# A change to a kernel

A Trainium2 kernel in raw Bass. Each change is traced through the code before it is run; then its result is given, and at the end why.

## The inputs

From the reference program:

~~~python
D_MODEL = 1024
BATCH = 1
SEQ = 512
DEPTH = 1
DEC_BATCH = 8
DEC_SEQ = 4
PAST_LEN = 4096
PAGE_SIZE = 128
ML_HEADS = 4
ML_DK = 128
ML_DV = 128
GLA_HEADS = 4
GLA_DK = 64
GLA_DV = 128
GLA_RANK = 16
GLA_TAU = 16.0
MIX_WIDTH = ML_HEADS * ML_DV + GLA_HEADS * GLA_DV
CHUNK = 64
N_MEM = 256
XA_HEADS = 4
XA_DH = D_MODEL // XA_HEADS
D_FF = 2816
EPS = 1e-6
IN_SIZES = (ML_HEADS * ML_DK, ML_HEADS * ML_DK, ML_HEADS * ML_DV, ML_HEADS, ML_HEADS, ML_HEADS * ML_DV,
            GLA_HEADS * GLA_DK, GLA_HEADS * GLA_DK, GLA_HEADS * GLA_DV, GLA_RANK, GLA_HEADS * GLA_DV)
D_IN = sum(IN_SIZES)
kernel_name = 'hymba_mlstm_gla_macaron_memxattn_step'
~~~

The reference program's inputs, by name, type and shape:

~~~text
x_prompt: float32 [1, 512, 1024]
x_sample: float32 [8, 4, 1024]
mem_prompt: float32 [1, 256, 1024]
cache_mem_k: float32 [1, 8, 256, 4, 256]
cache_mem_v: float32 [1, 8, 256, 4, 256]
state_mlstm_c: float32 [1, 8, 4, 128, 128]
state_mlstm_n: float32 [1, 8, 4, 128]
state_mlstm_m: float32 [1, 8, 4]
state_gla_s: float32 [1, 8, 4, 64, 128]
ffn1_norm_g: float32 [1, 1024]
ffn1_w_gate: float32 [1, 1024, 2816]
ffn1_w_up: float32 [1, 1024, 2816]
ffn1_w_down: float32 [1, 2816, 1024]
mix_norm_g: float32 [1, 1024]
w_in: float32 [1, 1024, 3608]
mlstm_b_i: float32 [1, 4]
mlstm_b_f: float32 [1, 4]
mlstm_out_g: float32 [1, 512]
gla_w_a2: float32 [1, 16, 256]
gla_b_a: float32 [1, 256]
gla_out_g: float32 [1, 512]
w_out: float32 [1, 1024, 1024]
xattn_norm_g: float32 [1, 1024]
mem_norm_g: float32 [1, 1024]
xattn_w_q: float32 [1, 1024, 1024]
xattn_w_k: float32 [1, 1024, 1024]
xattn_w_v: float32 [1, 1024, 1024]
xattn_w_o: float32 [1, 1024, 1024]
ffn2_norm_g: float32 [1, 1024]
ffn2_w_gate: float32 [1, 1024, 2816]
ffn2_w_up: float32 [1, 1024, 2816]
ffn2_w_down: float32 [1, 2816, 1024]
final_norm_g: float32 [1024]
~~~

## The kernel

This version passes the check below. Parts that the changes do not touch are left out, as marked.

~~~python
import concourse.bass as bass
from concourse import mybir
from contextlib import ExitStack
D = 1024
ND = D // 128
TP, B, TS = 512, 8, 4
NS = B * TS
T = TP + NS
HT = T // 2
FF = 2816
NF = FF // 128
H, DK, DV, GK = 4, 128, 128, 64
# ... lines 13 to 17 left out
LEVELS = 6
TAU = 16.0
Z_GA, Z_GATE, Z_GQ, Z_GK, Z_GV, Z_MQ, Z_MK, Z_MV, Z_MO, Z_GG, NZ = 0, 1, 2, 4, 6, 10, 14, 18, 22, 26, 30
COL_MQ, COL_MI, COL_MF, COL_MO, COL_GQ, COL_GA, COL_GG = 0, 1536, 1540, 1544, 2056, 3080, 3096
C_ID, C_ONE, C_LEVEL, C_CAUSAL = 0, 128, 256, 256 + (LEVELS + 1) * 64
# ... lines 23 to 33 stand in the diff
F32, F32R = mybir.dt.float32, mybir.dt.float32r
ALU, ACT, AX = mybir.AluOpType, mybir.ActivationFunctionType, mybir.AxisListType
def build(nc, a, o):
    ctx = ExitStack()
    with ctx:
        sems = {}
        def sem(name):
            if name not in sems:
                sems[name] = ctx.enter_context(nc.semaphore(name))
            return sems[name]
# ... lines 44 to 50 left out
        def at(name, shape, offset, dt=F32):
            size = 4
            for n in shape[1:]:
                size *= n
            assert offset + size <= END, name
            return nc.alloc_sbuf_tensor_at(name, shape, dt, offset=offset), (offset + size + 31) // 32 * 32
# ... lines 57 to 77 left out
        const, p = at("const", [128, N_CONST], p)
# ... lines 79 to 93 left out
        a2w, p = at("a2w", [RANK, H * GK], p)
        gate_b, p = at("gate_b", [64, 1], p)
        m0, p = at("m0", [H, B], p)
        scan_in, p = at("scan_in", [H, 3, B, TS + 1], p)
        s_lv, p = at("s_lv", [128, 2, 2, 2, NS], p)
        cols, p = at("cols", [128, NC, 3, H], p)
        il, p = at("il", [128, H, NC], p)
        q_pitch, s_pitch = NS + TS, 2 * NS + TS
# ... lines 102 to 107 stand in the diff
        gain_rows, p = at("gain_rows", [N_GAIN, 128], p)
        x_junk, p = at("x_junk", [128, D], p)
        assert p <= AT_W
        z, p = at("z", [128, NZ, T], AT_H)
        rows, p = at("rows", [H, 8, T], p)
# ... lines 113 to 145 left out
        v_s, kw_s, gk_s, gv_s = v1_tok[:, 0, :], kw_tok[:, 0, :], gk_tok[:, 0, :], gv_tok[:, 0, :]
# ... lines 147 to 199 left out
        ps = ctx.enter_context(nc.psum_tensor("ps", [128, 8, 512], F32))
# ... lines 201 to 204 left out
        S_SCORES = [9] + [k + 2 for k in S_DIFF]
        S_SUM = S_SCORES[-1] + 1
        S_IN, S_OUT, S_ROWS = S_SUM + 1, S_SUM + 2, S_SUM + 3
        ident = const[:, C_ID:C_ID + 128]
# ... lines 209 to 218 stand in the diff
            q = 2 * (buf % 4)
            return ps[:, q:q + 2, 0:HT]
        def k_bank(n):
            return ps[:, 4 + n % 3, :].rearrange("p (k m) -> p k m", k=2)
# ... lines 223 to 226 left out
        def by_head(bank, n=L):
# ... lines 228 to 268 left out
        def _(sp):
            raw_ready = [sem(f"raw_ready{n}") for n in range(4)]
            lo_done = sem("lo_done")
            sp.dma_start(const[:, 0:C_LEVEL], a["consts"][:, 0:C_LEVEL]).then_inc(sem("const_in"), 16)
# ... lines 273 to 319 left out
        def _(pool):
            steps = [0]
            def link(ins):
                steps[0] += 1
                ins.then_inc(sem("pool_chain"), 1)
                pool.wait_ge(sem("pool_chain"), steps[0])
            pool.wait_ge(sem("x_in3"), 16)
            pool.dma_start(const[:, C_LEVEL:], a["consts"][:, C_LEVEL:]).then_inc(sem("small_in"), 16)
# ... lines 328 to 428 left out
        def _(act):
# ... lines 430 to 432 left out
            def link(ins):
                steps[0] += 1
                ins.then_inc(sem("act_chain"), 1)
                act.wait_ge(sem("act_chain"), steps[0])
# ... lines 437 to 446 left out
            def norm_inverse(g, buf):
                act.preload_act_table_set(LOG_EXP)
                act.wait_ge(sem("norm_mm"), g + 1)
                act.activation(halves(sig[0][:, :]), pair(buf), ACT.Ln, bias=EPS, scale=1.0 / D).then_inc(evac, 1)
                act.wait_ge(evac, buf + 1)
                act.activation(rinv[:, :], sig[0][:, :], ACT.Exp, scale=-0.5).then_inc(sem("norm_inv"), 1)
# ... lines 453 to 541 left out
            def kv_evac(n):
# ... lines 543 to 546 left out
                act.activation(dst[:, 1, cols], ps[:, q + 1, :], ACT.Copy, scale=mem_r[:, 0, 1:2]).then_inc(evac, 1)
# ... lines 548 to 555 left out
            def level_exp(n):
                act.wait_ge(sem("lv_diff"), n)
                link(act.activation(lv_e[:, :, :], lv_e[:, :, :], ACT.Abs))
                act.activation(lv_e[:, :, :], lv_e[:, :, :], ACT.Exp, scale=-1.0 / TAU).then_inc(sem("lv_exp"), 1)
# ... lines 560 to 563 left out
            for k in range(NZ):
                split(U_IN + k + 2)
                if k == S_DECAY:
                    act.wait_ge(sem("y_decay"), 1)
                    link(act.activation(lv_e[:, :, :], decay[:, :, :], ACT.Abs))
                    link(act.activation(lv_e[:, :, :], lv_e[:, :, :], ACT.Exp, scale=-1.0))
# ... lines 570 to 572 left out
                if k == S_SUM:
                    act.wait_ge(sem("lv_qk"), LEVELS + 1)
                    act.activation(lv_e[:, :, :], decay[:, :, :], ACT.Exp, scale=1.0 / TAU).then_inc(sem("in_exp"), 1)
                if k == S_IN:
                    act.wait_ge(sem("in_diff"), 1)
                    act.activation(lv_e[:, :, :], lv_e[:, :, :], ACT.Exp, scale=1.0 / TAU).then_inc(sem("in_exp"), 1)
                if k == S_IN:
                    act.wait_ge(sem("y_rows"), 1)
                    link(act.activation(rows[:, R_T, :], rows[:, R_W, :], ACT.Abs))
                    link(act.activation(rows[:, R_T, :], rows[:, R_T, :], ACT.Exp, scale=-1.0))
                    act.activation(rows[:, R_T, :], rows[:, R_T, :], ACT.Ln, bias=1.0).then_inc(sem("log_rows"), 1)
                if k == S_ROWS:
                    act.wait_ge(sem("rows_made"), 1)
                    for dst, src, scale in ((R_WI, R_WI, 1.0), (R_EM, R_M, -1.0), (R_WL, R_WL, 1.0)):
                        act.activation(rows[:, dst, :], rows[:, src, :], ACT.Exp, scale=scale)\
# ... lines 588 to 601 left out
            def key_tokens(c):
# ... lines 603 to 605 left out
                for h in range(H):
                    ins = act.activation(kw_tok[:, h, :], ps[:, 4, h * DK:(h + 1) * DK], ACT.Copy,
                                         scale=cols[:, c, 1, h:h + 1])
# ... lines 609 to 626 left out
            def chunk_scales(c):
                act.wait_ge(sem("ssr_done"), c + 1)
                link(act.activation(rstd[:, :], ss8[:, :], ACT.Ln, bias=EPS, scale=1.0 / DV))
                act.activation(rstd[:, :], rstd[:, :], ACT.Exp, scale=-0.5).then_inc(sem("rstd_done"), 1)
                act.wait_ge(sem("rstd_done"), c + 1)
                for h in range(H):
                    ins = act.activation(y_tok[:, H + h, :], ps[:, 2, h * DV:(h + 1) * DV], ACT.Copy,
                                         scale=rstd[:, H + h:H + h + 1])
# ... lines 635 to 637 left out
                act.activation(y_hi[:, :, c * L:(c + 1) * L], y_raw[:, :, :], ACT.Copy).then_inc(sem("ym_hi"), 1)
            def sample_copies():
                act.wait_ge(sem("tok_mm"), 1)
                act.activation(v_s[:, 0:DV], ps[:, 6, 128:256], ACT.Copy).then_inc(sem("v_done"), 1)
# ... lines 642 to 648 stand in the diff
                act.wait_ge(sem("cols_made"), 2)
                act.activation(kw_s, ps[:, 6, 0:DK], ACT.Copy, scale=scol[:, 3:4]).then_inc(sem("kw_done"), 1)
            weights_exp(0)
            key_tokens(0)
# ... lines 653 to 668 left out
            link(act.activation(rstd[:, 0:2], ss8[:, 0:2], ACT.Ln, bias=EPS, scale=1.0 / DV))
            act.activation(rstd[:, 0:2], rstd[:, 0:2], ACT.Exp, scale=-0.5).then_inc(sem("rstd_done"), 1)
            act.wait_ge(sem("rstd_done"), NC + 1)
            act.activation(y_tok[:, 1, :], ps[:, 4, 0:DV], ACT.Copy, scale=rstd[:, 1:2]).then_inc(sem("y_gla"), 1)
# ... lines 673 to 696 left out
            def exp_rows(n_mx, heads, scores, dst):
                for h in range(heads):
                    ins = act.activation(dst(h), scores(h), ACT.Exp, bias=xmx[:, h:h + 1], scale=1.0 / 16,
# ... lines 700 to 755 left out
        def _(dve):
            pe_unit, evac = sem("pe_unit"), sem("evac")
            steps = [0]
            def link(ins):
                steps[0] += 1
                ins.then_inc(sem("dve_chain"), 1)
                dve.wait_ge(sem("dve_chain"), steps[0])
# ... lines 763 to 766 left out
            def add_square(r):
# ... lines 768 to 771 left out
                else:
                    dve.wait_ge(sem("acc_done"), r)
                    dve.tensor_tensor(acc[:, :], acc[:, :], sq[r % 2][:, :], ALU.add).then_inc(sem("acc_done"), 1)
# ... lines 775 to 829 left out
            def add_block(d, buf, scale):
                dve.scalar_tensor_tensor(out=halves(x[:, d, :].rearrange("p a t -> p (a t)")), in0=pair(buf),
                                         scalar=scale, in1=halves(x[:, d, :].rearrange("p a t -> p (a t)")),
                                         op0=ALU.mult, op1=ALU.add).then_inc(evac, 1)
# ... lines 834 to 837 left out
            def ffn_down(u0, b0, r0, g, gain):
                for k in range(24):
                    if k % 3 == 2:
                        d = k // 3
                        dve.wait_ge(pe_unit, u0 + k + 1)
                        add_block(slice(d, d + 1), b0 + d, 0.5)
# ... lines 844 to 848 left out
            def residual(u0, bufs, r0, g, gain, beside):
                for k in range(ND):
                    dve.wait_ge(pe_unit, u0 + k + 1)
                    add_block(slice(k, k + 1), bufs[k], 1.0)
# ... lines 853 to 872 left out
            def row(r, lo=0, hi=T):
# ... lines 874 to 878 left out
            def make_decay():
# ... lines 880 to 882 left out
                for n in range(2):
                    ins = dve.tensor_tensor_scan(decay[:, n, :], restart, lv_e[:, n, :], 0.0, ALU.mult, ALU.add)
                link(ins)
            def level_diff(n):
                half = 1 << (n - 1)
                if n >= 2:
                    dve.wait_ge(sem("lv_qk"), n - 1)
                if half <= 16:
                    dst = lv_e[:, :, :].rearrange("p f t -> p (f t)").rearrange("p (b t) -> p b t", t=2 * half)
                    src = decay[:, :, :].rearrange("p f t -> p (f t)").rearrange("p (b t) -> p b t", t=2 * half)
                    dve.tensor_tensor(dst, src, src[:, :, half - 1:half].broadcast_to(list(src.shape)),
                                      ALU.subtract).then_inc(sem("lv_diff"), 1)
                else:
                    dst = lv_e[:, :, 0:TP].rearrange("p f (b t) -> p f b t", t=2 * half)
                    src = decay[:, :, 0:TP].rearrange("p f (b t) -> p f b t", t=2 * half)
                    dve.tensor_tensor(dst, src, src[:, :, :, half - 1:half].broadcast_to(list(src.shape)),
                                      ALU.subtract).then_inc(sem("lv_diff"), 1)
            def level_qk(n):
# ... lines 901 to 906 left out
                dve.tensor_tensor(lv_qk[n % 2][:, :, :].rearrange("p (a f) t -> p a f t", a=2),
                                  z[:, Z_GQ:Z_GQ + 4, 0:TP].rearrange("p (a f) t -> p a f t", a=2),
                                  lv_e[:, :, 0:TP].unsqueeze(1).broadcast_to([128, 2, 2, TP]), ALU.mult)\
                   .then_inc(sem("lv_qk"), 1)
            def level_masked(m):
# ... lines 912 to 917 left out
                mask = level_mask(m).bitcast(mybir.dt.uint32).unsqueeze(1).unsqueeze(1)
                dve.copy_predicated(lv_acc[:, :, :, :].rearrange("p c (k r) t -> p r (c k) t", r=2),
                                    mask.broadcast_to([128, 2, 2 * NC, 64]),
                                    ps[:, bank:bank + 2, :].rearrange("p r (q t) -> p r q t", t=64))\
                   .then_inc(sem("lv_masked"), 1)
            def level_sum():
                dve.wait_ge(sem("lv_masked"), LEVELS + 1)
                dve.wait_ge(sem("zeros_set"), 1)
                for lo in (0, 64):
                    dve.tensor_scalar(gla_a[lo:lo + 64, :, :, lo:lo + 64], lv_acc[lo:lo + 64, :, :, :],
                                      GK ** -0.5, None, ALU.mult)
                dve.wait_ge(sem("lv_mm"), LEVELS + 2)
                m = LEVELS + 1
                for r in range(2):
                    ins = dve.tensor_scalar(gla_a[0:64, :, r::2, 64:128],
                                            ps[0:64, 4 + 2 * (m % 2) + r, :].rearrange("p (c k t) -> p c k t", c=NC, k=2),
# ... lines 934 to 944 stand in the diff
                dve.scalar_tensor_tensor(out=z[:, Z_GQ:Z_GQ + 2, :], in0=z[:, Z_GQ:Z_GQ + 2, :],
                                         scalar=GK ** -0.5, in1=lv_e[:, :, :], op0=ALU.mult, op1=ALU.mult)
                dve.tensor_copy(e_last[:, :, 0:NC], lv_e[:, :, L - 1:TP:L])
                link(dve.tensor_copy(e_last[:, :, NC:NC + B], lv_e[:, :, TP + TS - 1:T:TS]))
                for n in range(2):
                    src = decay[:, n, 0:TP].rearrange("p (c t) -> p c t", c=NC)
                    dve.tensor_tensor(lv_e[:, n, 0:TP].rearrange("p (c t) -> p c t", c=NC),
                                      src[:, :, L - 1:L].broadcast_to([128, NC, L]), src, ALU.subtract)
                    src = decay[:, n, TP:T].rearrange("p (b t) -> p b t", b=B)
                    ins = dve.tensor_tensor(lv_e[:, n, TP:T].rearrange("p (b t) -> p b t", b=B),
                                            src[:, :, TS - 1:TS].broadcast_to([128, B, TS]), src, ALU.subtract)
# ... lines 956 to 960 left out
            def make_rows():
                dve.wait_ge(sem("log_rows"), 1)
                link(dve.scalar_tensor_tensor(out=row(R_W), in0=row(R_W), scalar=0.0, in1=row(R_T), op0=ALU.min,
                                              op1=ALU.subtract))
                dve.tensor_tensor_scan(row(R_B), restart[0:H, :], row(R_W), 0.0, ALU.mult, ALU.add)
                dve.tensor_tensor_scan(row(R_M, 0, TP), row(R_W, 0, TP), row(R_U, 0, TP), 0.0, ALU.add, ALU.max)
                dve.memset(scan_in[:, 0, :, 0:1], -3.0e38)
                dve.tensor_copy(scan_in[:, 1, :, 0:1], m0[:, :].unsqueeze(2))
                dve.tensor_copy(scan_in[:, 0, :, 1:], by_seq(R_W))
                dve.memset(row(R_WI, 0, L), 0.0)
                link(dve.tensor_copy(scan_in[:, 1, :, 1:], by_seq(R_U)))
                link(dve.tensor_tensor_scan(scan_in[:, 2, :, :].rearrange("p b t -> p (b t)"),
                                            scan_in[:, 0, :, :].rearrange("p b t -> p (b t)"),
                                            scan_in[:, 1, :, :].rearrange("p b t -> p (b t)"), 0.0, ALU.add, ALU.max))
                link(dve.tensor_copy(by_seq(R_M), scan_in[:, 2, :, 1:]))
            def make_weight_rows():
                dve.tensor_tensor(row(R_U), row(R_U), row(R_B), ALU.subtract)
                dve.tensor_tensor(row(R_W), row(R_B), row(R_M), ALU.subtract)
                dve.tensor_copy(by_chunk(R_WI)[:, 1:NC, :],
                                by_chunk(R_M)[:, 0:NC - 1, L - 1:L].broadcast_to([H, NC - 1, L]))
                link(dve.tensor_copy(by_seq(R_WI), m0[:, :].unsqueeze(2).broadcast_to([H, B, TS])))
                dve.tensor_tensor(row(R_WI), row(R_WI), row(R_W), ALU.add)
                dve.tensor_tensor(by_chunk(R_WL), by_chunk(R_U), by_chunk(R_W)[:, :, L - 1:L].broadcast_to([H, NC, L]),
                                  ALU.add)
                dve.tensor_tensor(by_seq(R_WL), by_seq(R_U), by_seq(R_W)[:, :, TS - 1:TS].broadcast_to([H, B, TS]),
                                  ALU.add).then_inc(sem("rows_made"), 1)
# ... lines 987 to 991 left out
            for k in range(NZ):
                dve.wait_ge(pe_unit, U_IN + k + 1)
                dve.tensor_tensor(halves(z[:, k, :]), pair(B_IN + k if k < Z_GV else k % 2), halves(rinv[:, :]),
                                  ALU.mult).then_inc(evac, 1)
                split(U_IN + k + 2)
# ... lines 997 to 1006 stand in the diff
                    level_diff(S_DIFF.index(k) + 1)
                if k in S_QK:
                    level_masked(S_QK.index(k))
                    level_qk(S_QK.index(k) + 1)
                if k == S_SUM:
                    level_sum()
                if k == S_IN:
                    into_chunk()
                    dve.tensor_scalar(row(R_U), z[0:H, Z_GATE, :], gate_b[0:H, 0:1], None, ALU.add)
                    dve.tensor_scalar(row(R_W), z[32:32 + H, Z_GATE, :], gate_b[32:32 + H, 0:1], None, ALU.add)\
# ... lines 1017 to 1022 left out
                if k == S_ROWS + 2:
# ... lines 1024 to 1030 left out
                    for mask in (causal, s_causal):
                        link(dve.tensor_scalar(mask, mask, -1.0, 1.0e30, ALU.add, ALU.mult))
# ... lines 1033 to 1038 left out
            def chunk_weights(c):
                dve.wait_ge(sem("w_mm"), c + 1)
                if c:
                    dve.wait_ge(sem("p_done"), c)
                for h in range(H):
                    ins = dve.scalar_tensor_tensor(out=ew[:, h, :], in0=ps[:, 6, h * L:(h + 1) * L],
                                                   scalar=cols[:, c, 0, h:h + 1], in1=causal, op0=ALU.add, op1=ALU.min)
# ... lines 1046 to 1050 left out
            def chunk_products(c):
                dve.wait_ge(sem("w_exp"), c + 1)
                dve.wait_ge(sem("qk_mm"), c + 1)
                dve.scalar_tensor_tensor(out=pw[:, :, :], in0=by_head(3), scalar=DK ** -0.5, in1=ew[:, :, :],
                                         op0=ALU.mult, op1=ALU.mult).then_inc(sem("p_done"), 1)
# ... lines 1056 to 1069 left out
            def state_mlstm(c):
                dve.wait_ge(sem("cn_mm"), c + 1)
                if c:
                    dve.wait_ge(sem("cn_done"), c)
                    for h in range(H):
                        ins = dve.scalar_tensor_tensor(out=cn_st[:, h, :], in0=cn_st[:, h, :], scalar=il[:, h, c:c + 1],
                                                       in1=sums(3)[:, h // 2, h % 2, :], op0=ALU.mult, op1=ALU.add)
# ... lines 1077 to 1079 left out
            def state_gla(c):
# ... lines 1081 to 1083 left out
                for h in range(H):
                    r = 64 * (h % 2)
                    new = ps[r:r + 64, 5, h * DV:(h + 1) * DV]
                    if c:
                        ins = dve.scalar_tensor_tensor(out=s_st[r:r + 64, h, :], in0=s_st[r:r + 64, h, :],
                                                       scalar=e_last[r:r + 64, h // 2, c:c + 1], in1=new,
                                                       op0=ALU.mult, op1=ALU.add)
# ... lines 1091 to 1114 left out
            def sample_rows():
                dve.wait_ge(sem("zeros_set"), 6)
                for pr in range(2):
                    for r in range(2):
                        ins = dve.tensor_copy(s_row[pr][64 * r:64 * r + 64, :].rearrange("p (b x) -> p b x", b=B)
                                              [:, :, NS * r:NS * r + TS],
                                              z[64 * r:64 * r + 64, Z_GQ + pr, TP:T].rearrange("p (b t) -> p b t", b=B))
                ins.then_inc(sem("rows_filled"), 1)
            def sample_stats():
# ... lines 1124 to 1128 left out
                dve.scalar_tensor_tensor(out=ew_s, in0=ps[:, 7, 0:NS], scalar=scol[:, 0:1], in1=s_causal, op0=ALU.add,
# ... lines 1130 to 1132 left out
                dve.tensor_copy(il_s, ps[:, 7, 128:128 + H * NS].rearrange("p (h b t) -> p h b t", h=H, b=B)[:, :, :, TS - 1])
# ... lines 1134 to 1137 left out
                dve.tensor_copy(q_row[:, :, 0:last].rearrange("p h (b x) -> p h b x", x=q_pitch)[:, :, :, 0:TS],
                                q_in_s[:, :, 0:NS - TS].rearrange("p h (b t) -> p h b t", t=TS))
                dve.tensor_copy(q_row[:, :, last:last + TS], q_in_s[:, :, NS - TS:NS]).then_inc(sem("rows_filled"), 1)
                dve.tensor_tensor(s_qn.rearrange("p h (b t) -> p h b t", b=B),
                                  q_in_s.rearrange("p h (b t) -> p h b t", b=B),
                                  s_n[:, :, :].rearrange("p b h -> p h b").unsqueeze(3).broadcast_to([128, H, B, TS]),
                                  ALU.mult).then_inc(sem("qn_done"), 1)
            def sample_products():
                dve.wait_ge(sem("w_exp"), NC + 1)
# ... lines 1147 to 1153 stand in the diff
                                  own.unsqueeze(2).broadcast_to([128, B, DV]), ALU.mult).then_inc(sem("v_own"), 1)
            dve.memset(v1_tok[:, :, DV:DV + 1], 1.0).then_inc(sem("tok_set"), 1)
            chunk_weights(0)
            chunk_products(0)
# ... lines 1158 to 1194 left out
            dve.wait_ge(sem("n_mm"), 1)
            link(dve.tensor_tensor(s_n2[:, :, :], s_n[:, :, :], il_s.rearrange("p h b -> p b h"), ALU.mult))
            dve.tensor_tensor(s_n2[:, :, :].rearrange("p b h -> p h b"),
                              ps[:, 6, 0:H * B].rearrange("p (h b) -> p h b", h=H),
                              s_n2[:, :, :].rearrange("p b h -> p h b"), ALU.add).then_inc(sem("n_new"), 1)
# ... lines 1200 to 1205 left out
            dve.wait_ge(sem("n_mm"), 2)
# ... lines 1207 to 1209 left out
            def state_update(n):
# ... lines 1211 to 1217 left out
                scaled = dve.tensor_tensor(st, st, keep.unsqueeze(3).broadcast_to([128, 2, 4, DV]), ALU.mult)
# ... lines 1219 to 1226 left out
                dve.tensor_tensor(st, ps[:, q:q + 2, :], st, ALU.add).then_inc(evac, 1)
# ... lines 1228 to 1341 left out
        def _(pe):
            pe_unit, evac, lo_done = sem("pe_unit"), sem("evac"), sem("lo_done")
            def mm(out, lhsT, rhs, start=True, stop=True):
                return pe.matmul(out, lhsT, rhs, start=start, stop=stop)
            pe.wait_ge(sem("const_in"), 16)
            for c in range(NC):
                if c == 3:
                    pe.wait_ge(sem("x_act"), 1)
                    pe.wait_ge(sem("xs_in"), 16)
                    for d in range(ND):
                        pe.transpose(ps[:, 0, NS * d:NS * d + NS], xs_nat[:, d * 128:d * 128 + 128], const[0:NS, 0:NS])
                    pe.wait_ge(sem("gains_in"), 16 * 9)
                    pe.transpose(ps[:, 0, 256:256 + N_GAIN], gain_rows[:, :], const[0:N_GAIN, 0:N_GAIN])\
                      .then_inc(sem("gain_mm"), 1)
                pe.wait_ge(sem(f"x_in{c}"), 16)
                for d in range(ND):
                    ins = pe.transpose(ps[:, 2 * c + d // 4, 128 * (d % 4):128 * (d % 4) + 128],
                                       xp_nat[:, c, d * 128:d * 128 + 128], ident)
                ins.then_inc(sem("xT_mm"), 1)
            def norm(g, buf):
# ... lines 1362 to 1367 left out
                mm(pair(buf)[:, 0, :], ones, acc[:, 0:HT])
                mm(pair(buf)[:, 1, :], ones, acc[:, HT:T]).then_inc(sem("norm_mm"), 1)
            def unit(u, buf, hi, lo, k0, nk, first, last, only=None, made=None, base_=0, half_=None):
                for j in (range(nk) if only is None else (only,)):
                    wh = w_hi[u % 2][:, 128 * j:128 * j + 128]
                    wl = w_lo[u % 2][:, 128 * j:128 * j + 128]
                    for n, (w, m) in enumerate(((wh, hi), (wl, hi), (wh, lo))):
                        if made is not None and n in (0, 2):
                            pe.wait_ge(made[n // 2], base_ + j + 1)
                        for half in (range(2) if half_ is None else (half_,)):
                            ins = mm(ps[:, 2 * (buf % 4) + half, 0:HT], w, m[:, k0 + j, half * HT:(half + 1) * HT],
# ... lines 1379 to 1425 left out
            def decay_product():
                pe.wait_ge(evac, B_IN + Z_GV)
                pe.wait_ge(sem("small_in"), 16 * 6)
                for n in range(2):
# ... lines 1430 to 1435 stand in the diff
                    q_, k_ = z[:, Z_GQ:Z_GQ + 2, :], z[:, Z_GK:Z_GK + 2, :]
                    pe.wait_ge(evac, B_IN + Z_GV)
                    pe.wait_ge(sem("y_decay"), 1)
                else:
# ... lines 1440 to 1443 left out
                for c in range(NC):
                    for pr in range(2):
                        at_ = (c * 2 + pr) * 64
                        for j in range(2 if n <= LEVELS else 1):
                            for r in range(2):
                                rr = slice(64 * r, 64 * r + 64)
                                bank = 4 + 2 * (n % 2) + r
                                tt = slice(c * L + 64 * j, c * L + 64 * j + 64)
                                if n <= LEVELS:
                                    ins = mm(ps[64 * j:64 * j + 64, bank, at_:at_ + 64], k_[rr, pr, tt],
                                             q_[rr, pr, tt])
                                else:
                                    ins = mm(ps[0:64, bank, at_:at_ + 64], k_[rr, pr, tt],
                                             q_[rr, pr, c * L + 64:c * L + 128])
                if n == LEVELS + 1:
                    pe.wait_ge(sem("lv_masked"), n)
                    for m in range(3):
                        for h in range(H):
                            rr, pr = slice(64 * (h % 2), 64 * (h % 2) + 64), h // 2
                            k_ = s_lv[rr, m - 1, 1, pr, :] if m else z[rr, Z_GK + pr, TP:T]
                            q_ = s_lv[rr, m - 1, 0, pr, :] if m else z[rr, Z_GQ + pr, TP:T]
                            ins = mm(ps[NS * h:NS * h + NS, 4, NS * m:NS * m + NS], k_, q_)
                ins.then_inc(sem("lv_mm"), 1)
            for k in range(2, NZ):
# ... lines 1468 to 1474 left out
                if k == S_ROWS + 1:
                    pe.wait_ge(sem("rows_exp"), 3)
                    pe.wait_ge(sem("levels_done"), 1)
                    for c in range(NC):
                        for m, r in enumerate((R_U, R_WL, R_EM)):
                            at_ = 12 * c + 4 * m
                            pe.transpose(ps[:, 6, at_:at_ + H], rows[:, r, c * L:(c + 1) * L], const[0:H, 0:H])
                    for h in range(H):
                        ins = mm(ps[:, 6, 64 + NC * h:64 + NC * (h + 1)], sel[:, h, :], rows[:, R_WI, L - 1:TP:L])
                    ins.then_inc(sem("cols_mm"), 1)
            def spread(bank, r, tt, n):
                for h in range(H):
                    ins = mm(ps[:, bank, h * n:h * n + n], sel[:, h, :], rows[:, r, tt])
                return ins
            def to_tokens(bank, zb, blocks_, tt, n):
                for h in range(blocks_):
                    ins = pe.transpose(ps[0:n, bank, h * 128:h * 128 + 128], z[:, zb + h, tt], ident)
                return ins
            def weights(c):
                tt = slice(c * L, (c + 1) * L)
# ... lines 1495 to 1500 left out
            def scores_and_keys(c):
                tt = slice(c * L, (c + 1) * L)
                if c:
                    pe.wait_ge(sem("cn_done"), c)
                for h in range(H):
                    ins = mm(ps[:, 3, h * L:(h + 1) * L], z[:, Z_MK + h, tt], z[:, Z_MQ + h, tt])
                ins.then_inc(sem("qk_mm"), 1)
                to_tokens(4, Z_MK, 4, tt, L).then_inc(sem("k_mm"), 1)
            def values(c):
                tt = slice(c * L, (c + 1) * L)
# ... lines 1511 to 1518 left out
            def outputs(c):
                tt = slice(c * L, (c + 1) * L)
                pe.wait_ge(sem("p_done"), c + 1)
# ... lines 1522 to 1524 left out
                for h in range(H):
                    dst = sums(0)[:, h // 2, h % 2, :]
                    ins = mm(dst, pw[:, h, :], v1_tok[:, h, :], True, c == 0)
                    if c:
                        ins = mm(dst, q_in[:, h, :], cn_st[:, h, :], False, True)
# ... lines 1530 to 1533 left out
                for h in range(H):
                    dst = ps[:, 2, h * DV:(h + 1) * DV]
                    ins = mm(dst, gla_a[:, c, h, :], gv_tok[:, h, :], True, c == 0)
                    if c:
                        ins = mm(dst, z[:, Z_GQ + h // 2, tt], s_st[:, h, :], False, True)
                ins.then_inc(sem("gla_mm"), 1)
            def states(c):
                pe.wait_ge(sem("kw_done"), c + 1)
                for h in range(H):
                    ins = mm(sums(3)[:, h // 2, h % 2, :], kw_tok[:, h, :], v1_tok[:, h, :])
                ins.then_inc(sem("cn_mm"), 1)
                pe.wait_ge(sem("gk_done"), c + 1)
                for pr in range(2):
                    ins = mm(ps[:, 5, 256 * pr:256 * pr + 256], gk_tok[:, pr, :],
                             gv_tok[:, 2 * pr:2 * pr + 2, :].rearrange("p h v -> p (h v)"))
                ins.then_inc(sem("gs_mm"), 1)
            def back(c):
                pe.wait_ge(sem("y_ml"), c + 1)
                pe.wait_ge(sem("y_gla"), c + 1)
                for j in range(2 * H):
                    ins = pe.transpose(ps[:, j // H, L * (j % H):L * (j % H) + L], y_tok[:, j, :], ident)
                ins.then_inc(sem("back_mm"), 1)
            def sample_tokens():
                tt = slice(TP, T)
                pe.wait_ge(sem("gk_done"), NC)
                for zb, step_, col in ((Z_MK, 1, 0), (Z_MV, 1, 128), (Z_GK, 2, 256), (Z_GV, 1, 384)):
                    for h in range(H):
                        ins = mm(ps[NS * h:NS * h + NS, 6, col:col + 128], z[:, zb + h // step_, tt], ident)
# ... lines 1562 to 1564 left out
                for h in range(H):
                    mm(ps[NS * h:NS * h + NS, 7, 0:NS], sel[:, h, 0:NS], rows[:, R_W, tt])
                for m, r in enumerate((R_U, R_WL, R_EM)):
                    for h in range(H):
                        mm(ps[NS * h:NS * h + NS, 7, NS + m:NS + m + 1], rows[:, r, tt], const[0:H, h:h + 1])
                for h in range(H):
                    mm(ps[NS * h:NS * h + NS, 7, 64:64 + NS], z[:, Z_MK + h, tt], z[:, Z_MQ + h, tt])
                for h in range(H):
                    mm(ps[:, 7, 128 + NS * h:128 + NS * h + NS], sel[:, h, :], rows[:, R_WI, tt])
                pe.transpose(ps[:, 7, 256:256 + NS], s_nrow[:, :], const[0:NS, 0:NS]).then_inc(sem("stat_mm"), 1)
            def sample_heads():
                pe.wait_ge(sem("p_done"), NC + 1)
# ... lines 1577 to 1579 left out
                mm(ps[:, 5, DV:DV + 1], p_heads, ones[:, 0:1], True, False)
                mm(ps[:, 5, DV:DV + 1], q_in[:, 1, :], ones[:, 0:1], False, True)
                for h in range(H):
                    mm(ps[NS * h:NS * h + NS, 5, 0:DV], p_heads[:, NS * h:NS * h + NS], v_s[:, 0:DV], True, False)
                pe.wait_ge(sem("rows_filled"), 2)
                pe.wait_ge(sem("state_in"), 16 * H)
                for b in range(B):
                    for h in range(H):
                        ins = mm(ps[NS * h:NS * h + NS, 5, 0:DV], q_row[:, h, NS * b:NS * b + NS], ring[:, h, b, :],
# ... lines 1589 to 1593 left out
                for pr in range(2):
                    mm(ps[64 * pr:64 * pr + 64, 4, 0:DV], ga_heads[:, 64 * pr:64 * pr + 64], gv_s, True, False)
                for b in range(B):
                    for pr in range(2):
                        ins = mm(ps[64 * pr:64 * pr + 64, 4, 0:DV], s_row[pr][:, 2 * NS * b:2 * NS * (b + 1)],
                                 gla_ring[:, pr, b, :], False, b == B - 1)
# ... lines 1600 to 1606 stand in the diff
                if n == 0:
                    pe.wait_ge(sem("v_own"), 2)
                pe.wait_ge(evac, buf - 3)
                for e in range(2):
                    if n < 4:
                        rr, keys, vo = slice(NS * (2 * (n // 2) + e), NS * (2 * (n // 2) + e + 1)), kw_s, v_own[0]
                    else:
                        rr, keys, vo = slice(64 * e, 64 * e + 64), gk_s, v_own[1]
                    ins = mm(ps[:, 2 * (buf % 4) + e, :], keys[rr, :], vo[rr, j:j + 4, :].rearrange("p b v -> p (b v)"))
# ... lines 1616 to 1634 left out
            def out_half(k, half):
                pe.wait_ge(lo_done, U_OUT + k + 1)
                pe.wait_ge(sem("ym_lo"), NC - 1 if half == 0 else NC + 1)
                unit(U_OUT + k, B_OUT + k, y_hi, y_lo, 0, 8, True, True, half_=half)
# ... lines 1639 to 1641 left out
            for j in range(2):
                ins = pe.transpose(ps[:, 7, 128 * j:128 * j + 128], y_tok[:, j, :], ident)
# ... lines 1644 to 1646 left out
            pe.transpose(ps[0:NS, 6, 128:128 + DK], s_n2[:, :, :].rearrange("p b h -> p (b h)"), ident)\
              .then_inc(sem("n_mm"), 1)
# ... lines 1649 to 1652 left out
            for k in range(2, ND):
# ... lines 1654 to 1656 left out
                if k in (3, 5):
# ... lines 1658 to 1661 left out
                    for d in range(4):
                        for mb in range(2):
                            col = MEM * (d % 2) + 128 * mb
                            at_ = (4 * n + d) * 128
                            ins = pe.transpose(ps[:, q + d // 2, col:col + 128], mem_nat[:, mb, at_:at_ + 128], ident)
                    ins.then_inc(sem("memT_mm"), 1)
            pe.wait_ge(evac, B_MEM[1] + 1)
            for u in range(16):
# ... lines 1670 to 1673 left out
                for kt in range(2):
                    k = 2 * (u % 4) + kt
                    cols = slice(512 * kt, 512 * kt + 512)
                    for mb in range(2):
                        dst, toks = ps[:, 2 * (buf % 4) + mb, :], slice(128 * mb, 128 * mb + 128)
                        mm(dst, mem_hi[:, k, toks], w_hi[u % 2][:, cols], k == 0, False)
                        mm(dst, mem_hi[:, k, toks], w_lo[u % 2][:, cols], False, False)
                        ins = mm(dst, mem_lo[:, k, toks], w_hi[u % 2][:, cols], False, k == 7)
# ... lines 1682 to 1684 left out
                if u in (9, 10):
# ... lines 1686 to 1688 left out
                    for k in range(4):
                        for mb in range(2):
                            col = MEM * (k % 2) + 128 * mb
                            at_ = (4 * n + k) * 128
                            ins = pe.transpose(ps[:, q + k // 2, col:col + 128], mem_k_nat[:, mb, at_:at_ + 128], ident)
# ... lines 1694 to 1775 left out
            for mb in range(2):
                ins = pe.transpose(ps[:, 4, 128 * mb:128 * mb + 128], prob[:, 0, 128 * mb:128 * mb + 128], ident)
            ins.then_inc(sem("pT_mm"), 1)
            pe.wait_ge(sem("pT_copied"), NC + 1)
            for b in range(B):
                buf = V_BUF[b]
                pe.wait_ge(sem(f"kv_in{buf}"), 16 * (K_BUF.count(buf) + V_BUF[:b + 1].count(buf)))
                for mb in range(2):
                    for h in range(H):
                        ins = mm(ps[32 * h:32 * h + 32, 5, 0:256], q_pad[:, H * mb + h, b, :],
# ... lines 1786 to 1788 left out
            for dd in range(2):
                ins = pe.transpose(ps[:, 6, 128 * dd:128 * dd + 128], s_av[:, 128 * dd:128 * dd + 128], ident)
            ins.then_inc(sem("pT_mm"), 1)
            pe.wait_ge(lo_done, U_XO + 1)
            for half in range(2):
                pe.wait_ge(sem("av_lo"), NC - 1 if half == 0 else NC + 1)
                unit(U_XO, B_XO, xn_hi, xn_lo, 0, 8, True, True, half_=half)
# ... lines 1796 to 1803 left out
            for c in range(NC + 1):
# ... lines 1805 to 1807 left out
                for d in range(ND):
                    if c == 0:
                        pe.wait_ge(sem("yf_done"), d + 1)
                    ins = pe.transpose(ps[0:n, 2 * (c % 4) + d // 4, 128 * (d % 4):128 * (d % 4) + 128],
                                       yf[:, d, c * L:c * L + n], ident)
# ... lines 1813 to 1818 left out
_OUTS = [("y_prompt", (1, TP, D)), ("y_sample", (B, TS, D)), ("mem_k", (1, 1, MEM, H, D // H)),
         ("mem_v", (1, 1, MEM, H, D // H)), ("mlstm_c_p", (1, 1, H, DK, DV)), ("mlstm_n_p", (1, 1, H, DK)),
         ("mlstm_m_p", (1, 1, H)), ("gla_s_p", (1, 1, H, GK, DV)), ("mlstm_c_s", (1, B, H, DK, DV)),
         ("mlstm_n_s", (1, B, H, DK)), ("mlstm_m_s", (1, B, H)), ("gla_s_s", (1, B, H, GK, DV))]
def _constants(np):
    c = np.zeros((128, N_CONST), np.float32)
    c[:, C_ID:C_ID + 128] = np.eye(128)
    c[:, C_ONE:C_ONE + 128] = 1.0
    s, t = np.arange(128)[:, None] % 64, np.arange(64)[None, :]
    for n in range(LEVELS + 1):
        if n == 0:
            mask = s == t
        else:
            half = 1 << (n - 1)
            mask = (s // (2 * half) == t // (2 * half)) & (s % (2 * half) < half) & (t % (2 * half) >= half)
        c[:, C_LEVEL + 64 * n:C_LEVEL + 64 * n + 64] = mask * GK ** -0.5
    s, t = np.arange(128)[:, None], np.arange(128)[None, :]
# ... lines 1836 to 1854 stand in the diff
    return c, sel
def kernel(**inputs):
    import numpy as _np
    import concourse.bacc as _bacc
    from concourse import mybir as _mybir
# ... lines 1860 to 1872 left out
~~~

## The check

Each version is built for the chip and then run in the instruction-level simulator with its race detector on. The run must end, and the outputs must be finite and agree with the reference within bounds. A version can fail by a data race, a semaphore race, a deadlock, NaN or inf, wrong values, a read of memory that it has not written, or a refusal by the build. The simulator fills memory that was never written with NaN and refuses most reads of bytes that still belong to an earlier tile. The race detector takes semaphore waits and drains, with what follows from them, as order. Queue order serves between TensorE's matmuls and transposes, except in the row-tile case below; on another engine it does not order a compute instruction's write after an earlier compute instruction's read, whatever the distance. It also counts as data races, when nothing orders them, two engines on one PSUM bank and 32-partition quadrant, reads included; two matmuls from different row tiles of one tiling mode into one bank and quadrant; and two Pool instructions in which different Q7 cores both read or both write the same 16 partitions, the cores being counted from each operand's start partition. A wait on an engine's compute instruction covers its earlier compute instructions. Most reads of SBUF or PSUM bytes last written under another tensor's name are refused, padding included.

## Change 1, to the kernel above

~~~diff
--- before.py
+++ after.py
@@ -23,11 +23,7 @@
 C_RESTART = C_CAUSAL + 128
 C_SCAUSAL = C_RESTART + T
 C_OWN = C_SCAUSAL + NS
-C_HEAD = C_OWN + B
-C_HALF = C_HEAD + H
-C_OWNHEAD = C_HALF + 2
-C_SLEVEL = C_OWNHEAD + H * B
-N_CONST = C_SLEVEL + 3 * NS
+N_CONST = C_OWN + B
 G_FFN1, G_MIX, G_XA, G_MEM, G_FFN2, G_FIN, G_ML, G_GLA, G_BA, N_GAIN = 0, 8, 16, 24, 32, 40, 48, 52, 56, 58
 LOG_EXP = "natural_log_exp_and_others"
 UNIT = 1024
@@ -102,6 +98,10 @@
         s_row1, p = at("s_row1", [128, B * s_pitch], p)
         s_row0, _ = at("s_row0", [128, B * s_pitch], AT_SQ - T * 4)
         s_row = [s_row0, s_row1]
+        own_causal, p = at("own_causal", [128, B + NS + 3 * NS], p)
+        of_head, p = at("of_head", [128, H], p)
+        of_half, p = at("of_half", [128, 2], p)
+        own_head, p = at("own_head", [128, H * B], p)
         p = AT_H
         xp_nat, p = at("xp_nat", [128, NC, D], p)
         xs_nat, p = at("xs_nat", [NS, D], p)
@@ -209,10 +209,9 @@
         ones = const[:, C_ONE:C_ONE + 128]
         causal = const[:, C_CAUSAL:C_CAUSAL + 128]
         restart = const[:, C_RESTART:C_RESTART + T]
-        s_causal = const[:, C_SCAUSAL:C_SCAUSAL + NS]
-        own = const[:, C_OWN:C_OWN + B]
-        of_head = const[:, C_HEAD:C_HEAD + H]
-        own_head = const[:, C_OWNHEAD:C_OWNHEAD + H * B]
+        s_causal = own_causal[:, 0:NS]
+        own = own_causal[:, NS:NS + B]
+        s_level = own_causal[:, NS + B:].rearrange("p (n t) -> p n t", n=3)
         def level_mask(n):
             return const[:, C_LEVEL + 64 * n:C_LEVEL + 64 * n + 64]
         def pair(buf):
@@ -642,7 +641,7 @@
                 act.activation(gv_s, ps[:, 6, 384:512], ACT.Copy).then_inc(sem("gv_done"), 1)
                 for r in range(2):
                     ins = act.activation(gk_s[:, 64 * r:64 * r + 64], ps[:, 6, 256 + 64 * r:320 + 64 * r], ACT.Copy,
-                                         scale=const[:, C_HALF + r:C_HALF + r + 1])
+                                         scale=of_half[:, r:r + 1])
                 ins.then_inc(sem("gk_done"), 1)
                 act.wait_ge(sem("w_arg"), NC + 1)
                 act.activation(ew_s, ew_s, ACT.Exp).then_inc(sem("w_exp"), 1)
@@ -934,11 +933,11 @@
                                             GK ** -0.5, None, ALU.mult)
                 link(ins)
                 link(dve.tensor_tensor(s_ta, ps[:, 4, 0:3 * NS].rearrange("p (n t) -> p n t", n=3),
-                                       const[:, C_SLEVEL:C_SLEVEL + 3 * NS].rearrange("p (n t) -> p n t", n=3), ALU.mult))
+                                       s_level, ALU.mult))
                 link(dve.tensor_tensor(s_a, s_ta[:, 0, :], s_ta[:, 1, :], ALU.add))
                 link(dve.tensor_tensor(s_a, s_a, s_ta[:, 2, :], ALU.add))
                 link(dve.tensor_tensor(ga_heads.rearrange("p (h t) -> p h t", h=H), s_a.unsqueeze(1).broadcast_to([128, H, NS]),
-                                       of_head.unsqueeze(2).broadcast_to([128, H, NS]), ALU.mult))
+                                       of_head[:, :].unsqueeze(2).broadcast_to([128, H, NS]), ALU.mult))
             e_last = hf[0][:, 0:2 * (NC + B)].rearrange("p (f n) -> p f n", f=2)
             def into_chunk():
                 dve.wait_ge(sem("in_exp"), 1)
@@ -997,10 +996,16 @@
                 if k == S_DECAY:
                     dve.wait_ge(sem("small_in"), 16 * 6)
                     dve.wait_ge(sem("a2_mm"), 1)
+                    dve.tensor_copy(own_causal[:, :], ps[:, 4, 320:320 + B + 4 * NS])
                     for n in range(2):
                         ins = dve.tensor_scalar(halves(decay[:, n, :]), ps[:, 4 + 2 * n:6 + 2 * n, 0:HT],
                                                 gains[:, G_BA + n:G_BA + n + 1], None, ALU.add)
                     ins.then_inc(sem("y_decay"), 1)
+                    link(dve.tensor_reduce(of_head[:, :], ident.rearrange("p (h t) -> p h t", h=H), AX.X, ALU.add))
+                    dve.tensor_tensor(of_half[:, :], of_head[:, 0:2], of_head[:, 2:4], ALU.add)
+                    link(dve.tensor_tensor(own_head[:, :].rearrange("p (h b) -> p h b", h=H),
+                                           of_head[:, :].unsqueeze(2).broadcast_to([128, H, B]),
+                                           own.unsqueeze(1).broadcast_to([128, H, B]), ALU.mult))
                 if k == S_DECAY + 1:
                     make_decay()
                 if k in S_DIFF:
@@ -1147,7 +1152,7 @@
                 link(dve.scalar_tensor_tensor(out=p_s, in0=ps[:, 7, 64:64 + NS], scalar=DK ** -0.5, in1=ew_s,
                                               op0=ALU.mult, op1=ALU.mult))
                 dve.tensor_tensor(p_heads.rearrange("p (h t) -> p h t", h=H), p_s.unsqueeze(1).broadcast_to([128, H, NS]),
-                                  of_head.unsqueeze(2).broadcast_to([128, H, NS]), ALU.mult).then_inc(sem("p_done"), 1)
+                                  of_head[:, :].unsqueeze(2).broadcast_to([128, H, NS]), ALU.mult).then_inc(sem("p_done"), 1)
             def own_values(n):
                 src = (v_s[:, 0:DV], gv_s)[n]
                 dve.tensor_tensor(v_own[n][:, :, :], src.unsqueeze(1).broadcast_to([128, B, DV]),
@@ -1430,6 +1435,12 @@
                     for half in range(2):
                         ins = mm(ps[:, 4 + 2 * n + half, 0:HT], a2w[:, 128 * n:128 * n + 128],
                                  z[0:RANK, Z_GA, half * HT:(half + 1) * HT])
+                for h in range(H):
+                    rr, id32 = slice(NS * h, NS * h + NS), const[0:NS, 0:NS]
+                    mm(ps[rr, 4, 320:320 + NS + B], id32, const[0:NS, C_SCAUSAL:C_SCAUSAL + NS + B])
+                    for n in range(3):
+                        ins = mm(ps[rr, 4, 320 + B + NS * (n + 1):320 + B + NS * (n + 2)], id32,
+                                 const[0:NS, C_LEVEL + 64 * n:C_LEVEL + 64 * n + NS])
                 ins.then_inc(sem("a2_mm"), 1)
             def level_scores(n):
                 if n == 0:
@@ -1600,7 +1611,7 @@
                 ins.then_inc(sem("heads_mm"), 1)
                 pe.wait_ge(sem("kw_done"), NC + 1)
                 pe.wait_ge(sem("gk_done"), NC + 1)
-                mm(ps[:, 6, 0:H * B], kw_s, own_head).then_inc(sem("n_mm"), 1)
+                mm(ps[:, 6, 0:H * B], kw_s, own_head[:, :]).then_inc(sem("n_mm"), 1)
             def sample_update(n):
                 j = 4 * (n % 2)
                 buf = B_UPD[n]
@@ -1836,19 +1847,9 @@
     c[:, C_CAUSAL:C_CAUSAL + 128] = s <= t
     t = np.arange(T)
     c[:, C_RESTART:C_RESTART + T] = np.where(t < TP, t % L != 0, t % TS != 0)
-    row, s, t = np.arange(128)[:, None] // NS, np.arange(128)[:, None] % NS, np.arange(NS)[None, :]
-    own = s // TS == np.arange(B)[None, :]
-    heads = row == np.arange(H)[None, :]
-    c[:, C_OWN:C_OWN + B] = own
-    c[:, C_HEAD:C_HEAD + H] = heads
-    c[:, C_HALF:C_HALF + 2] = row % 2 == np.arange(2)[None, :]
-    c[:, C_OWNHEAD:C_OWNHEAD + H * B] = (heads[:, :, None] & own[:, None, :]).reshape(128, H * B)
-    c[:, C_SCAUSAL:C_SCAUSAL + NS] = (s <= t) & (s // TS == t // TS)
-    for n in range(3):
-        half = max(1 << n >> 1, 1)
-        mask = s == t if n == 0 else ((s // (2 * half) == t // (2 * half)) & (s % (2 * half) < half)
-                                      & (t % (2 * half) >= half))
-        c[:, C_SLEVEL + NS * n:C_SLEVEL + NS * n + NS] = mask * GK ** -0.5
+    c[0:2 * NS, C_OWN:C_OWN + B] = np.arange(2 * NS)[:, None] % NS // TS == np.arange(B)[None, :]
+    s, t = np.arange(NS)[:, None], np.arange(NS)[None, :]
+    c[0:NS, C_SCAUSAL:C_SCAUSAL + NS] = (s <= t) & (s // TS == t // TS)
     sel = np.zeros((H, H * 128), np.float32)
     for h in range(H):
         sel[h, h * 128:(h + 1) * 128] = 1.0
~~~

### Trace

1. The hunks in order.
   - Constants: C_HEAD, C_HALF, C_OWNHEAD and C_SLEVEL go, and N_CONST becomes C_OWN + B.
   - SBUF: `own_causal` [128,136], `of_head` [128,4], `of_half` [128,2] and `own_head` [128,32] are placed after `s_row1`.
   - Views: `s_causal`, `own` and `s_level` now look into `own_causal`.
   - ACT `sample_copies`: the scale comes from `of_half`.
   - DVE `level_sum`: reads `s_level` and `of_head[:, :]`.
   - DVE at S_DECAY: a copy out of PSUM bank 4, a reduce and two products.
   - DVE `sample_products`: reads `of_head[:, :]`.
   - PE `decay_product`: 16 matmuls into bank 4, columns 320 up.
   - PE: the `n_mm` product reads `own_head[:, :]`.
   - `_constants`: fills only OWN and SCAUSAL on low rows.

2. Column bookkeeping. C_CAUSAL = 256 + 7·64 = 704, C_RESTART = 832, C_SCAUSAL = 1376, C_OWN = 1408, N_CONST = 1416 (it was 1550). The first new matmul reads const columns 1376 to 1415, which are causal (32) and then own (8), and writes ps columns 320 to 359. For n = 0, 1, 2 the outputs start at 320 + 8 + 32(n+1) = 360, 392, 424, and the last ends at 456. The copy takes 320 to 456, which is 136 wide. In `own_causal`, 0:32 is causal, 32:40 is own and 40: is three levels of 32. All three views match, and bank 4 ends at 512. The decay product uses columns 0 to 271, so nothing overlaps.

3. Values. Each output is `id32.T @ const[0:32, ...]`, so row 32h + m gets const row m. The old tables used s = p % 32, which is the same replication. For levels, old half was `max(1 << n >> 1, 1)`: 1, 1, 2. The kept level table has half 1 for n = 1 and half 2 for n = 2, with s == t for n = 0, both scaled by GK**-0.5 = 0.125. Rows and columns 0 to 31 of the 64-wide pattern equal the 32-wide one. Products with 0 and 1 of values 0, 1 and 0.125 keep them exact. The in-place step later, (mask − 1)·1e30, therefore still gives exact 0 for an allowed entry.

4. `of_head` sums the identity over blocks of 32: row p has its one in block p // 32, hence the old `heads`. `of_half` column r adds blocks r and r + 2, so it is one where (p // 32) % 2 == r, as before. `own_head[h,b]` = of_head·own, the old conjunction. These values agree.

5. Is the const data in SBUF when PE reads it? `decay_product` has `pe.wait_ge(sem("small_in"), 16 * 6)` before its loops, and the Pool DMA of `const[:, C_LEVEL:]` increments that semaphore. The identity columns came with `const_in`. DVE makes the same small_in wait before using these results. Rows 32 and above of SCAUSAL are never taken by the new matmuls, and `np.zeros` fills them anyway.

6. Do the new matmuls disturb accumulation in bank 4? All are start=True, stop=True, and the decay matmul before them is complete with its single start. By the Trainium skill's "PSUM — Partial Sum Buffer" page, a first matmul clears bits and not data, so columns 0:272 keep their sums. The later `level_scores` matmuls also start afresh.

7. Row tiles: `id32` and its right side lie in rows 0 to 31, with outputs at quadrants 0, 32, 64 and 96. The decay matmul uses 16 rows at partition 0, also row tile 0. No two different row tiles meet there. The next writers are `level_scores(0)` with 64-row tiles into banks 4 and 5, behind `y_decay`.

8. Bank ordering. `.then_inc(sem("a2_mm"), 1)` now hangs on `ins` of the last added matmul (h = 3, n = 2); the skill's "TensorE: Matmul & The Clock Gate" page says matmuls complete in program order, so it covers the decay product. The semaphore still counts one. DVE waits `a2_mm` ≥ 1 and then copies bank 4. The copy has no increment, but the two tensor_scalars follow and the last increments `y_decay`, which under the check's rule covers earlier instructions of DVE. PE waits for `y_decay` before overwriting bank 4. Is bank 4 free before the new writes? `pe.wait_ge(evac, B_IN + Z_GV)` stands first, and units from Z_GV on use `k % 2`, banks 0 to 3. This closes.

9. Inside DVE: the reduce is linked, and that wait covers the earlier `own_causal` copy too. `of_half` then reads `of_head` after the link. `own_head` reads `of_head` and `own` after it as well. Its own link covers the `of_half` write. No read follows a write without a wait. Both inputs of each product start at partition 0 in SBUF, and the copy has one PSUM input.

10. Does ACT see `of_half`? It is written after the `y_decay` increment, so that wait alone would not do. But ACT later runs `act.wait_ge(sem("lv_diff"), n)`, incremented by a DVE subtract issued after the links. `sample_copies` comes far behind it. The operand is [128,1] fp32, a legal scale.

11. Does PE see `own_head`? `sample_heads` waits `p_done` at NC + 1, which DVE increments in `sample_products`, well after S_DECAY. `level_sum` reads `s_level` on DVE after the S_DECAY links. The in-place scaling of `s_causal` at S_ROWS + 2 follows the same links, and all readers of the mask come later. `own` is in separate columns and is unchanged by it.

12. Space. const was 6200 B, padded to 6208; now it is 5664 B, already a multiple of 32, so 544 B are saved. New: 544 + 32 + 32 + 128 = 736 B. Net growth is 192 B. Would this run past END? The printed assert in `at` bounds each placement by END, but END and many allocations are in left-out lines, so the total cannot be formed. The verdict cannot rest on it, though it remains a residual risk, since `own_head` lies last.

13. Other operands: `tensor_reduce(out, in, AX.X, ALU.add)` is a free-axis reduction of 4 by 32 in fp32. The positional order of axis and op is not confirmed by a printed call. Every printed use of the removed C_ names is replaced. `of_head` and `own_head` are tensors now, and every printed use slices them.

14. Weighing: no printed line yields a fault. The riskiest new access is the DVE copy of bank 4 against the later score matmuls, and the `y_decay` increment two instructions further on, with PE's wait for it, closes it. The 192 B of growth is the unproved remainder. The forecast is a pass.

Verdict before the run: it passes the check (chance of passing: 80 in 100).

### Result

The version passed the check. It also gave the right result on a Trainium2 chip.

## Why change 1 passed

A near version failed with a data race:

~~~text
PsumBankConflict: PSUM bank conflict (core 0): PE WRITE(ps) and the earlier DVE READ(ps) both use PSUM bank 4, partitions 0-31, and nothing orders them: the earlier instruction is DVE instruction #243 and engine PE is only synchronized with DVE instructions through #242.
Prior Instruction I-2143 : DVE TensorCopy out=[dt.float32@own_causal_88_set:[[136, 128], [1, 136]]] in=[dt.float32@ps_set+2368:[[4096, 128], [1, 136]]] 
[cut]
~~~

From that version to this one:

~~~diff
--- before.py
+++ after.py
@@ -997,9 +997,9 @@
                     dve.wait_ge(sem("small_in"), 16 * 6)
                     dve.wait_ge(sem("a2_mm"), 1)
+                    dve.tensor_copy(own_causal[:, :], ps[:, 4, 320:320 + B + 4 * NS])
                     for n in range(2):
                         ins = dve.tensor_scalar(halves(decay[:, n, :]), ps[:, 4 + 2 * n:6 + 2 * n, 0:HT],
                                                 gains[:, G_BA + n:G_BA + n + 1], None, ALU.add)
                     ins.then_inc(sem("y_decay"), 1)
-                    dve.tensor_copy(own_causal[:, :], ps[:, 4, 320:320 + B + 4 * NS])
                     link(dve.tensor_reduce(of_head[:, :], ident.rearrange("p (h t) -> p h t", h=H), AX.X, ALU.add))
                     dve.tensor_tensor(of_half[:, :], of_head[:, 0:2], of_head[:, 2:4], ALU.add)
~~~

The weak point is PSUM bank 4 between the new table copy and the next PE writes. In `decay_product` the 16 new matmuls write columns 320 to 455, and the last carries `a2_mm`, for which DVE waits. DVE then runs `dve.tensor_copy(own_causal[:, :], ps[:, 4, 320:320 + B + 4 * NS])`, and only after it the two `tensor_scalar`, the second carrying `y_decay`. `level_scores(0)` waits `pe.wait_ge(sem("y_decay"), 1)` before it writes banks 4 and 5. The check states that a wait on an engine's compute instruction covers its earlier compute instructions, so the copy is covered.

In the near version the copy stands after the `y_decay` increment. The message names DVE #243, the TensorCopy at `ps_set+2368`, which is 4·512 + 320, and says PE is synchronized only through #242, which is likely the `tensor_scalar` that carries `y_decay`. The PE write is not named; likely it is a `level_scores(0)` matmul. Disjoint columns would not help: the PSUM page has two engines collide on a bank and 32-partition quadrant whatever the address. The passing version ran right on the chip; the near version on a chip is not run.

The trace in hindsight. Step 8 decided it: the copy precedes the instruction that increments `y_decay`, and PE waits for that before overwriting bank 4; step 14 named the same pair. One false step: step 1 says "a reduce and two products", but `of_half` is made with `ALU.add`, so it is a reduce, one sum and one product (step 4 has it right). Step 12 rested on left-out lines for the 192 B growth, and step 13 left the argument order of `tensor_reduce` open; the pass settles both for this build.

To carry over. When a new read of a PSUM bank is added beside an existing handoff, check that it is issued before the instruction whose increment lets the other engine write that bank and quadrant again, even where the columns differ.
